# A change to a kernel

A Trainium2 kernel in raw Bass. Each change is traced through the code before it is run; then its result is given, and at the end why.

## The inputs

From the reference program:

~~~python
D_MODEL = 1024
BATCH = 1
SEQ = 1024
DEPTH = 1
DEC_BATCH = 1
DEC_SEQ = 64
PAST_LEN = 512
CHUNK = 64
EPS = 1e-6
SSD_HEADS = 8
SSD_HEAD_DIM = 64
SSD_INNER = SSD_HEADS * SSD_HEAD_DIM
SSD_GROUPS = 2
SSD_STATE = 64
CONV_W = 4
CONV_CH = SSD_INNER + 2 * SSD_GROUPS * SSD_STATE
FOX_HEADS = 4
FOX_HEAD_DIM = 64
FOX_INNER = FOX_HEADS * FOX_HEAD_DIM
FOX_BLOCK = 128
MLP_GROUPS = 4
MLP_GROUP_DIM = 64
MLP_INNER = MLP_GROUPS * MLP_GROUP_DIM
MLP_CHUNK = 128
D_MIX = SSD_INNER + FOX_INNER + MLP_INNER
PROJ_SIZES = (SSD_INNER, CONV_CH, SSD_HEADS, FOX_INNER, FOX_INNER, FOX_INNER, FOX_HEADS, MLP_INNER, MLP_INNER)
D_PROJ = SSD_INNER + CONV_CH + SSD_HEADS + 3 * FOX_INNER + FOX_HEADS + 2 * MLP_INNER
PEER_HEADS = 8
PEER_KEYS = 128
PEER_EXPERTS = PEER_KEYS * PEER_KEYS
PEER_D_KEY = 256
PEER_TOPK = 16
PEER_BLOCK = 256
kernel_name = "hymba_ssd_fox_chunkmlp_peer_stream_step"
~~~

The reference program's inputs, by name, type and shape:

~~~text
x_prompt: float32 [1, 1024, 1024]
x_sample: float32 [1, 64, 1024]
c_prompt: float32 [1, 1024]
c_sample: float32 [1, 1024]
cache_fox_k: float32 [1, 1, 512, 4, 64]
cache_fox_v: float32 [1, 1, 512, 4, 64]
cache_fox_logf: float32 [1, 1, 512, 4]
state_ssm: float32 [1, 1, 8, 64, 64]
state_conv: float32 [1, 1, 3, 768]
norm1_g: float32 [1, 1024]
norm2_g: float32 [1, 1024]
w_ada: float32 [1, 1024, 6144]
b_ada: float32 [1, 6144]
w_in: float32 [1, 1024, 2572]
conv_w: float32 [1, 4, 768]
conv_b: float32 [1, 768]
dt_bias: float32 [1, 8]
a_log: float32 [1, 8]
d_skip: float32 [1, 8]
ssd_norm_g: float32 [1, 512]
q_norm_g: float32 [1, 64]
k_norm_g: float32 [1, 64]
fgate_b: float32 [1, 4]
w_s: float32 [1, 4, 128, 128]
b_s: float32 [1, 4, 128]
w_out: float32 [1, 1024, 1024]
peer_wq: float32 [1, 1024, 2048]
peer_keys: float32 [1, 8, 2, 128, 128]
peer_u: float32 [1, 16384, 1024]
peer_v: float32 [1, 16384, 1024]
~~~

## The kernel

This version passes the check below. Parts that the changes do not touch are left out, as marked.

~~~python
from contextlib import ExitStack
import concourse.bass as bass
from concourse import mybir
F32 = mybir.dt.float32
U32 = mybir.dt.uint32
ALU = mybir.AluOpType
ACT = mybir.ActivationFunctionType
X = mybir.AxisListType.X
P = 128
DM = 1024
KD = DM // P
SEQ, TS, PAST = 1024, 64, 512
NT = SEQ // P
NPAST = PAST // P
EPS = 1e-6
H, HD, G, NS = 8, 64, 2, 64
SI = H * HD
NB = 6
FH, FD = 4, 64
CB = 48
GONE = -1e30
AUG = 97
PH, PK, TK = 8, 128, 16
NSLOT = PH * TK
RING = 8
BATCH = 4
C_XBC, C_Z, C_QK, C_UM, C_VFD = 0, 768, 1280, 1792, 2304
DPROJ = 2572
N_VFD = 268
S_BIAS, S_SIGN, S_ALOG, S_DSKIP, S_GSSD, S_GQ, S_GK, S_BS = 0, 12, 24, 32, 40, 552, 616, 680
class Chain:
    def __init__(self, eng, sem):
        self.eng, self.sem, self.base, self.n = eng, sem, 0, 0
    def __call__(self, ins):
        ins.then_inc(self.sem, 1)
        self.n += 1
        self.eng.wait_ge(self.sem, self.base + self.n)
    def loop(self, i, per, first):
        self.base, self.n = i * per + first, 0
def prev(eng, sem, value):
    if not isinstance(value, int) or value > 0:
        eng.wait_ge(sem, value)
def build(nc, a, o, stop_after=None):
    with ExitStack() as ctx:
        sems = {}
        def sb(name, shape, dt=F32):
            return ctx.enter_context(nc.sbuf_tensor(name, shape, dt))
        def sem(name):
            if name not in sems:
                sems[name] = ctx.enter_context(nc.semaphore(name))
            return sems[name]
        bank = [ctx.enter_context(nc.psum_tensor(f"bank{i}", [P, 512], F32)) for i in range(8)]
        xmid = nc.dram_tensor("xmid", [SEQ + P, DM], F32).ap()
        ident, ones, upto, after = (sb(n, [P, P]) for n in ("ident", "ones", "upto", "after"))
        maskq = sb("maskq", [P, P])
        small = sb("small", [P, 684])
        modc = sb("modc", [P, CB, 2])
        gain1, gain2 = sb("gain1", [P, KD, 2]), sb("gain2", [P, KD, 2])
        badac, n1c, n2c = sb("badac", [P, CB]), sb("n1c", [P, KD]), sb("n2c", [P, KD])
        silc = sb("silc", [P, KD, 2])
        aneg = sb("aneg", [P, H])
        s_const, s_smallin, s_silc, s_mod, s_init = (sem(n) for n in ("consts", "small_in", "silu_c", "mod", "init"))
        dchain, achain, pchain = sem("dve_chain"), sem("act_chain"), sem("pool_chain")
        N_KEYS = 2 * PH * PK
        shared = sb("shared", [P, KD * DPROJ])
        wqT = shared[:, 0:2 * PH * DM].rearrange("p (a n) -> p a n", n=DM)
        keysT = shared[:, 2 * PH * DM:2 * PH * DM + N_KEYS]
        PA = ExitStack()
        def sa(name, shape, dt=F32):
            return PA.enter_context(nc.sbuf_tensor(name, shape, dt))
        with PA:
            win = shared[:, :].rearrange("p (k n) -> p k n", k=KD)
            wout = sa("wout", [P, KD, DM])
            wada = wout[:, :, :].rearrange("p k (b n) -> p b k n", b=2)
            kh = sa("kh", [P, FH, SEQ])
            vh = sa("vh", [P, NT, FH, FD + 1])
            g1row = sa("g1row", [P, 2, DM])
            wsT, bsT = sa("wsT", [P, 4, P]), sa("bsT", [P, 4])
            cwc, cbc = sa("cwc", [P, NB, 4]), sa("cbc", [P, NB])
            xt = sa("xt", [P, DM])
            xn = sa("xn", [P, DM])
            hT = sa("hT", [P, KD, P])
            xbc = sa("xbc", [P, NB, P + 3])
            xc = sa("xc", [P, NB, P])
            zs = sa("zs", [P, SI])
            um = sa("um", [P, 512])
            xtok = sa("xtok", [P, 640])
            sq = um
            mod_row = (xtok[0:2, 0:512], um[0:2, :])
            qa, ka = sa("qa", [P, FH, AUG]), sa("ka", [P, FH, AUG])
            kc, qT = sa("kc", [P, FH, P]), sa("qT", [P, FH, P])
            vt = sa("vt", [P, FH, FD + 1])
            E = sa("E", [P, H * P])
            cbm = sa("cbm", [P, G, P])
            xdt = sa("xdt", [P, SI])
            xde = sa("xde", [P, SI])
            st = sa("st", [P, SI])
            y, y2 = xdt, xde
            pT = sa("pT", [P, 9, P])
            segr = pT[:, 0:H, :].rearrange("p h n -> p (h n)")
# ... lines 101 to 116 left out
            FIRST = lambda n: isinstance(n, int) and n == 0
            T_OF = lambda n: TS if FIRST(n) else P
            SHORT, LONG = NPAST, NT
            assert SHORT < NT - 1
            @block.sync
            def _(sp):
# ... lines 123 to 125 left out
                def ada(c):
                    sp.dma_start(wada[:, c % 2], wv[:, :, 512 * c:512 * c + 512]).then_inc(sem(f"ada_in{c % 2}"), 16)
# ... lines 128 to 145 left out
                def stores(n, T, kd, vd, fdst, xrow, xsrc, xnext):
                    prev(sp, sem("xmid_ready"), n)
                    sp.dma_start(xt[0:T, :], xsrc).then_inc(sem("x_again"), 16)
                    if xnext is not None:
                        sp.wait_ge(sem("xT"), n + 1)
                        sp.dma_start(xn[:, :], xnext).then_inc(sem("x_in"), 16)
# ... lines 152 to 170 left out
                sp.dma_start(o["conv_s"], xbc[:, :, 0:3]).then_inc(sem("state_stored"), 16)
                with sp.Fori(0, NT - 1) as t:
                    rows = bass.ds(t * P, P)
                    stores(t + 1, P, o["kp"][rows, :], o["vp"][rows, :], o["fp"][rows, :], xmid[rows, :], a["x_prompt"][rows, :], a["x_prompt"][bass.ds(t * P + P, P), :])
                rows = slice(SEQ - P, SEQ)
                stores(NT, P, o["kp"][rows, :], o["vp"][rows, :], o["fp"][rows, :], xmid[rows, :], a["x_prompt"][rows, :], None)
                sp.wait_ge(sem("state"), NT + 1)
                for g in range(G):
                    sp.dma_start(o["ssm_p"][64 * g:64 * g + 64, :], st[64 * g:64 * g + 64, 256 * g:256 * g + 256]).then_inc(sem("state_stored"), 16)
                sp.wait_ge(sem("conv_hist"), NT + 1)
                sp.dma_start(o["conv_p"], xbc[:, :, 0:3]).then_inc(sem("state_stored"), 16)
                for name, times in (("k_stored", NT + 1), ("v_stored", NT + 1), ("f_stored", NT + 1), ("xmid_stored", NT + 1),
                                    ("state_stored", 6), ("vn_stored", 1)):
                    sp.wait_ge(sem(name), 16 * times)
            @block.gpsimd
            def _(pool):
# ... lines 187 to 189 left out
                for tile, cmp, fill, step, chan in ((ident, ALU.not_equal, 1.0, -1, 1), (upto, ALU.is_ge, 0.0, 1, -1), (after, ALU.is_gt, 0.0, -1, 1),
                                                    (maskq, ALU.is_ge, GONE, -1, 1)):
                    last = pool.affine_select(out=tile[:, :], in_=tile[:, :], pattern=[[step, P]], compare_op=cmp, fill=fill, base=0, channel_multiplier=chan)
                last.then_inc(s_const, 1)
                pool.memset(vh[:, :, :, :], 0.0).then_inc(pchain, 1)
# ... lines 195 to 207 left out
            def _(pe):
                def mod_turned(c):
                    if c == 0:
                        pe.wait_ge(s_const, 1)
                    pe.wait_ge(sem("mod_row"), c + 1)
                    for b in range(4):
                        mm = pe.transpose(bank[2][:, 2 * (4 * c + b):2 * (4 * c + b) + 2], mod_row[c % 2][:, b * P:(b + 1) * P], ident[0:2, 0:2])
                    mm.then_inc(sem("mod_turned"), 1)
# ... lines 216 to 224 left out
                def turn(out, src, w):
                    return pe.transpose(out, src, ident[0:w, 0:w])
                def x_turned(n):
                    T = T_OF(n)
                    pe.wait_ge(sem("xn"), n + 1)
                    prev(pe, sem("y_gated"), n)
                    for k in range(KD):
                        mm = turn(bank[k // 4][:, (k % 4) * P:(k % 4) * P + T], xn[0:T, k * P:(k + 1) * P], T)
                    mm.then_inc(sem("xT"), 1)
# ... lines 234 to 251 left out
                def tile(n, HT, last=False):
                    T = T_OF(n)
                    pe.wait_ge(sem("hT_dve"), n + 1)
                    pe.wait_ge(sem("hT_act"), n + 1)
                    if FIRST(n):
                        pe.wait_ge(sem("w_in"), 16)
                    else:
# ... lines 259 to 266 left out
                    prev(pe, sem("pT_exp"), n * 24)
                    if FIRST(n):
                        pe.wait_ge(sem("past_kept"), NPAST)
                    for bk, col, w, name in ((7, C_VFD, N_VFD, "vfd_mm"), (5, C_QK, 512, "qk_mm"), (4, C_Z, 512, "z_mm"), (6, C_UM, 512, "um_mm")):
# ... lines 271 to 298 left out
                    pe.wait_ge(sem("qT"), 2 * n + 1)
                    if not FIRST(n):
                        pe.wait_ge(sem("hist_kept"), n)
                        pe.wait_ge(sem("hist_reset"), 1)
# ... lines 303 to 328 left out
                    HB = HT // 4
# ... lines 330 to 343 left out
                    def weigh(h):
                        pe.wait_ge(sem("pT_exp"), n * 24 + 6 * (h + 1))
                        probs, own = ((pT, pT[:, 8, :]), (pT2, pown))[h % 2]
                        for j in range(HT):
                            pe.matmul(bank[2][0:T, h * 65:h * 65 + 65], probs[:, j, 0:T], vh[:, j, h, :], start=(j == 0), stop=False)
                        pe.matmul(bank[2][0:T, h * 65:h * 65 + 65], own[0:T, 0:T], vt[0:T, h, :], start=False, stop=True).then_inc(sem("pv"), 1)
# ... lines 350 to 358 left out
                    for half, ready in enumerate(("mix_y", "fox_out")):
# ... lines 360 to 362 left out
                        mm.then_inc(sem("mixT_mm"), 1)
                        if not last and half == 0:
                            x_turned(n + 1)
                    pe.wait_ge(sem("state"), n + 1)
                    if FIRST(n):
                        pe.wait_ge(sem("w_out"), 16)
                    for half in range(2):
# ... lines 370 to 375 left out
                with pe.Fori(0, SHORT) as t:
                    tile(t + 1, SHORT)
                with pe.Fori(SHORT, NT - 1) as t:
                    tile(t + 1, LONG)
                tile(NT, LONG, last=True)
            @block.scalar
            def _(act):
# ... lines 383 to 387 left out
                def power(out, src, mean_of, done):
                    then(act.activation(out, src, ACT.Ln, scale=1.0 / mean_of, bias=EPS))
                    act.activation(out, out, ACT.Exp, scale=-0.5).then_inc(sem(done), 1)
                def x_gained(n):
                    T = T_OF(n)
                    act.wait_ge(sem("xT"), n + 1)
                    prev(act, sem("um_mm"), n)
                    ci = 1 if FIRST(n) else 0
                    if FIRST(n):
                        act.wait_ge(s_mod, 1)
                    for k in range(4, 8):
                        ins = act.activation(hT[:, k, 0:T], bank[1][:, (k - 4) * P:(k - 4) * P + T], ACT.Identity, scale=gain1[:, k, ci:ci + 1], bias=modc[:, k, ci:ci + 1])
                    ins.then_inc(sem("hT_act"), 1)
# ... lines 401 to 414 left out
                def tile(n, HT, keep_at, last=False):
                    T = T_OF(n)
# ... lines 417 to 451 left out
                    HB = HT // 4
                    per = 24 // (4 * (HB + 1))
                    for h in range(FH):
                        for c in range(HB + 1):
                            i = h * (HB + 1) + c
                            bk = 5 + (c + 1) % 3 if HB == 2 else (5, 6)[c == 0]
                            act.wait_ge(sem("key_scores"), n * 24 + (i + 1) * per)
                            if h > 1 and c == 0:
                                act.wait_ge(sem("pv"), n * 4 + h - 1)
# ... lines 461 to 465 left out
                            else:
                                ins = act.activation((pT[0:T, 8, 0:T], pown[0:T, 0:T])[h % 2], bank[bk][0:T, 0:T], ACT.Exp)
                            ins.then_inc(sem("pT_exp"), per)
                        if h == 2:
                            act.wait_ge(sem("v_var"), n + 1)
                            act.wait_ge(sem("y_gated"), n + 1)
                            then(act.activation(y2[0:T, :], y[0:T, :], ACT.Square, accum_out=ysum[0:T, :]))
                            norms = [(vr[0:T, :], var[0:T, :], 64, "v_rstd"), (yr[0:T, :], ysum[0:T, :], SI, "y_sq")]
                            if not last:
                                act.wait_ge(sem("x_in"), 16 * n + 32)
                                prev(act, sem("xmid_stored"), n * 16)
# ... lines 477 to 480 left out
                            for out, _, _, done in norms:
                                act.activation(out, out, ACT.Exp, scale=-0.5).then_inc(sem(done), 1)
                    if keep_at is not None:
                        act.wait_ge(sem("pv"), n * 4 + 4)
                        act.activation(kh[0:AUG, :, bass.ds(keep_at * P, P)], kc[0:AUG, :, :], ACT.Copy)
# ... lines 486 to 488 left out
                    for half in range(2):
                        act.wait_ge(sem("mixT_mm"), 2 * n + half + 1)
                        act.activation(mixT[:, 4 * half:4 * half + 4, 0:T], bank[6 + half][:, :].rearrange("p (j n) -> p j n", j=4)[:, :, 0:T], ACT.Copy).then_inc(sem("mixT"), 1)
                    if not last:
                        x_gained(n + 1)
                start = then.n
                tile(0, NPAST, None)
                per = then.n - start
                for tiles, HT in (((0, SHORT), SHORT), ((SHORT, NT - 1), LONG)):
                    with act.Fori(*tiles) as t:
                        then.loop(t, per, start + per)
                        tile(t + 1, HT, t)
                then.base, then.n = 0, start + per * NT
                tile(NT, LONG, NT - 1, last=True)
            @block.vector
            def _(dve):
                then = Chain(dve, dchain)
                def bc(ap, shape):
                    return ap.broadcast_to(shape)
                dve.wait_ge(s_smallin, 16 * 17)
                dve.wait_ge(sem("mod_turned"), 12)
                then(dve.tensor_tensor(modc[:, :, :], bank[2][:, 0:96].rearrange("p (b c) -> p b c", c=2), bc(badac[:, :].rearrange("p (b c) -> p b c", c=1), [P, CB, 2]), ALU.add))
                for gain, nrm, at in ((gain1, n1c, 8), (gain2, n2c, 32)):
                    then(dve.tensor_scalar(gain[:, :, :], modc[:, at:at + KD, :], 1.0, None, ALU.add))
                    then(dve.tensor_tensor(gain[:, :, :], gain[:, :, :], bc(nrm[:, :].rearrange("p (b c) -> p b c", c=1), [P, KD, 2]), ALU.mult))
                then(dve.memset(fcar[:, :], 0.0))
                dve.sem_inc(s_mod, 1)
                def x_scaled(n):
                    T = T_OF(n)
                    dve.wait_ge(sem("rstd"), n + 1)
                    dve.tensor_scalar(xn[0:T, :], xn[0:T, :], rstd[0:T, 0:1], None, ALU.mult).then_inc(sem("xn"), 1)
                def x_gained(n):
                    T = T_OF(n)
                    ci = 1 if FIRST(n) else 0
                    dve.wait_ge(sem("xT"), n + 1)
                    prev(dve, sem("um_mm"), n)
                    for k in range(4):
                        ins = dve.tensor_scalar(hT[:, k, 0:T], bank[0][:, k * P:k * P + T], gain1[:, k, ci:ci + 1], modc[:, k, ci:ci + 1], ALU.mult, ALU.add)
                    ins.then_inc(sem("hT_dve"), 1)
# ... lines 528 to 530 left out
                for i in range(2 * KD):
                    if i >= 2:
                        dve.wait_ge(sem("gate_row"), i - 1)
                    dve.tensor_scalar(diag[:, i % 2, :], ident[:, :], modc[:, 16 + i % KD, i // KD:i // KD + 1], None, ALU.mult).then_inc(sem("diag"), 1)
                dve.wait_ge(sem("gate_row"), 2 * KD)
                for i in range(4):
                    then(dve.tensor_copy(g1row[:, i // 2, 512 * (i % 2):512 * (i % 2) + 512], bank[2 + i][:, :]))
                dve.nop().then_inc(sem("setup_read"), 1)
                dve.wait_ge(sem("a_exp"), 1)
                then(dve.tensor_scalar(aneg[:, :], aneg[:, :], -1.0, None, ALU.mult))
                then(dve.tensor_tensor(wsT[:, :, :], wsT[:, :, :], bc(upto[:, :].rearrange("p (g n) -> p g n", g=1), [P, 4, P]), ALU.mult))
                then(dve.tensor_scalar(small[:, S_GQ:S_GQ + FD], small[:, S_GQ:S_GQ + FD], FD ** -0.5, None, ALU.mult))
                dve.wait_ge(s_init, 2)
                dve.wait_ge(s_mod, 1)
# ... lines 545 to 553 left out
                def tile(n, HT, last=False):
                    T = T_OF(n)
                    smp = FIRST(n)
                    ci = 1 if smp else 0
                    dve.wait_ge(sem("xbc_copied"), n + 1)
# ... lines 559 to 573 left out
                    prev(dve, sem("v_stored"), n * 16)
                    if not smp:
                        dve.wait_ge(sem("pv"), n * 4)
                        dve.wait_ge(sem("hist_kept"), n)
# ... lines 578 to 580 left out
                    prev(dve, sem("f_stored"), n * 16)
                    dve.tensor_scalar(lg[0:T, 0:FH], dtc[0:T, 0:FH], -1.0, None, ALU.mult)
                    dve.tensor_tensor(lg[0:T, FH:12], dtc[0:T, FH:12], aneg[0:T, :], ALU.mult).then_inc(sem("lg"), 1)
                    dve.wait_ge(sem("lg"), n + 1)
# ... lines 585 to 632 left out
                    dve.wait_ge(sem("qT"), 2 * n + 1)
                    dve.tensor_scalar(qa[0:T, :, 96], mx[0:T, :], -1.0, None, ALU.mult).then_inc(sem("q_max"), 1)
                    dve.wait_ge(sem("um_gelu"), n + 1)
                    g3 = lambda ap: ap.rearrange("p (h d) -> p h d", d=64)
                    gc = lambda ap: bc(ap.rearrange("p (h d) -> p h d", d=1), [T, 4, 64])
                    then(dve.tensor_reduce(mu[0:T, :], g3(um[0:T, 256:512]), X, ALU.add))
                    then(dve.tensor_scalar(mu[0:T, :], mu[0:T, :], 1.0 / 64, None, ALU.mult))
                    then(dve.tensor_tensor(g3(cen[0:T, :]), g3(um[0:T, 256:512]), gc(mu[0:T, :]), ALU.subtract))
                    if not smp:
                        dve.wait_ge(sem("vn_stored"), 16)
                    prev(dve, sem("mlp_mm"), n)
# ... lines 644 to 666 left out
                    dve.tensor_tensor(g3(vn[0:T, :]), g3(cen[0:T, :]), gc(vr[0:T, :]), ALU.mult).then_inc(sem("vn"), 1)
                    if not last:
                        x_scaled(n + 1)
                    dve.wait_ge(sem("mlp_mm"), n + 1)
# ... lines 671 to 675 left out
                    dve.tensor_tensor(g3(mix[0:T, 512:768]), o3[:, :, 0:FD], gc(rden[0:T, :]), ALU.mult).then_inc(sem("fox_out"), 1)
                    if not last:
                        x_gained(n + 1)
                    dve.wait_ge(sem("x_again"), 16 * n + 16)
# ... lines 680 to 684 left out
                tile(0, NPAST)
                per = then.n - first
                dve.wait_ge(sem("state_stored"), 48)
                dve.wait_ge(sem("y_mm"), 1)
# ... lines 689 to 694 left out
                start = then.n
                for tiles, HT in (((0, SHORT), SHORT), ((SHORT, NT - 1), LONG)):
                    with dve.Fori(*tiles) as t:
                        then.loop(t, per, start)
                        tile(t + 1, HT)
                then.base, then.n = 0, start + per * (NT - 1)
                tile(NT, LONG, last=True)
        with ExitStack() as PB:
            def sp_(name, shape, dt=F32):
                return PB.enter_context(nc.sbuf_tensor(name, shape, dt))
# ... lines 705 to 709 left out
            h2p, xp = sp_("h2p", [P, DM]), sp_("xp", [P, DM])
            dg = sp_("dg", [P, RING, P])
            yout = sp_("yout", [P, DM])
            mrow = [rows[:, 0, :], yout[:, :], rows[:, 1, :], xp[:, :], rows[:, 2, :], rows[:, 3, :]]
# ... lines 714 to 721 left out
            eidx = sp_("eidx", [P, NSLOT], U32)
            dots, ge = sp_("dots", [P, NSLOT]), sp_("ge", [P, NSLOT])
            gsum = sp_("gsum", [P, PH])
            ss2, rs2 = sp_("ss2", [P, 1]), sp_("rs2", [P, 1])
            block = PB.enter_context(nc.Block())
            TB = lambda n: TS if isinstance(n, int) and n == 0 else P
            SLOTS = lambda n: NSLOT // 2 if isinstance(n, int) and n == 0 else NSLOT
            BEFORE = lambda n: n * NSLOT - NSLOT // 2 if not isinstance(n, int) or n else 0
            NSTAGE = 32
            AT_SQUARE, AT_H2, AT_TURN, AT_TURNED, AT_S, AT_COPY, AT_TOP, AT_CAND = 2, 3, 4, 5, range(6, 14), (8, 10, 12, 14), (9, 11, 13, 15), 16
            AT_BEST, AT_E2, AT_GATES, AT_EARLY = 21, 22, 23, 24
            FIRST = lambda n: isinstance(n, int) and n == 0
            heads = lambda n: PH // 2 if FIRST(n) else PH
            FOLDS = (0, 1, 2, 3, 8, 9, 10, 11, 4, 5, 6, 7, 12, 13, 14, 15)
            AFTER_TURN, AFTER_S = 9, (11, 12, 15, 15)
            QUARTER = lambda n, c: (0, 2, 1, 3)[c] if FIRST(n) else c
            S_BANK = lambda n, c: 4 + c % 2 if FIRST(n) else 2 + c
            TURN_BANK = lambda n: 6 if FIRST(n) else 0
            def row_source(i):
                r, k = divmod(i, KD)
                r = (1, 3, 0, 2, 4, 5)[r]
                return (gain2[:, k, r % 2:r % 2 + 1], modc[:, 24 + k, r % 2:r % 2 + 1], modc[:, 40 + k, r % 2:r % 2 + 1])[r // 2]
            def row_part_of(i):
                r, k = divmod(i, KD)
                return mrow[(1, 3, 0, 2, 4, 5)[r]][:, 512 * (k // 4):512 * (k // 4) + 512]
            def stages(n, j):
                m = NSTAGE * BATCH // SLOTS(n)
                return range(j * m, (j + 1) * m)
            @block.sync
            def _(sp):
                def load(n, src):
                    prev(sp, sem("x_taken"), n)
                    sp.dma_start(xm[:, :], src).then_inc(sem("xm_in"), 16)
                def store(n, dst):
                    sp.wait_ge(sem("y_ready"), n + 1)
                    sp.dma_start(dst, yout[0:TB(n), :]).then_inc(sem("y_stored"), 16)
                for half in (slice(0, TS), slice(TS, P)):
                    sp.dma_start(xm[half, :], xmid[SEQ:SEQ + TS, :]).then_inc(sem("xm_in"), 16)
                load(1, xmid[0:P, :])
                store(0, o["ys"])
                with sp.Fori(0, NT - 1) as t:
                    load(t + 2, xmid[bass.ds(t * P + P, P), :])
                    store(t + 1, o["yp"][bass.ds(t * P, P), :])
                store(NT, o["yp"][SEQ - P:SEQ, :])
                sp.wait_ge(sem("y_stored"), 16 * (NT + 1))
            @block.gpsimd
            def _(pool):
                pool.iota(iota[:, :], [[1, TK]], base=0, channel_multiplier=0, allow_small_or_imprecise_dtypes=True)
                pool.memset(zero[:, :], 0.0).then_inc(sem("iota"), 1)
                def peer(n):
                    at = NSLOT - SLOTS(n)
                    for k in range(SLOTS(n)):
                        if k == 0:
                            pool.wait_ge(sem("routed_early"), n + 1)
                            pool.sem_inc(sem("pool_fence"), 1)
                        if k == NSLOT // 2:
                            pool.wait_ge(sem("routed"), n + 1)
                            pool.sem_inc(sem("pool_fence"), 1)
                        pool.wait_ge(sem("slot_free"), BEFORE(n) + k + 1)
                        pool.sem_inc(sem("pool_fence"), 1)
                        pool.indirect_dma_start(ring[:, k % RING, :], None, a["uv"], bass.IndirectOffsetOnAxis(eidx[:, at + k:at + k + 1], 0)).then_inc(sem(f"landed{k % RING}"), 16)
                peer(0)
                with pool.Fori(0, NT) as t:
                    peer(t + 1)
            @block.tensor
            def _(pe):
                def row_part(i):
                    pe.wait_ge(sem("diag2"), i + 1)
                    if i >= 8:
                        pe.wait_ge(sem("row2_read"), i // 4 - 1)
                    pe.matmul(bank[6 + (i // 4) % 2][:, P * (i % 4):P * (i % 4) + P], ones[:, :], dg[:, i % 2, :], start=True, stop=True).then_inc(sem("row2"), 1)
                def front(n, stage):
                    if stage == AT_TURN:
                        pe.wait_ge(sem("h2"), n + 1)
                        prev(pe, sem("h2T"), n)
                        for k in range(KD):
                            mm = pe.transpose(bank[TURN_BANK(n) + k // 4][:, (k % 4) * P:(k % 4) * P + P], h2[:, k * P:(k + 1) * P], ident[:, :])
                        mm.then_inc(sem("h2T_mm"), 1)
                    if stage in AT_S:
                        c, half = divmod(AT_S.index(stage), 2)
                        pe.wait_ge(sem("h2T"), n + 1)
                        prev(pe, sem("s_copied"), n * 4 - 4 + c + 1 if not FIRST(n) else c - 1)
                        q = QUARTER(n, c)
                        for k in range(4 * half, 4 * half + 4):
                            mm = pe.matmul(bank[S_BANK(n, c)][:, :], h2T[:, k, 0:P], wk[:, k, 512 * q:512 * q + 512], start=(k == 0), stop=(k == KD - 1))
                        if half:
                            mm.then_inc(sem("s_mm"), 1)
                def peer(n, j):
                    T = TB(n)
                    if j == 0:
                        prev(pe, sem("y_ready"), n)
                        for c in range(2):
                            pe.matmul(bank[6 + c][0:T, :], zero[:, 0:T], rows[:, 0, 0:512], start=True, stop=False)
                    pe.wait_ge(sem("dg"), BEFORE(n) // BATCH + j + 1)
                    for k in range(j * BATCH, (j + 1) * BATCH):
                        for c in range(2):
                            mm = pe.matmul(bank[6 + c][0:T, :], dg[:, k % RING, 0:T], ring[:, k % RING, DM + 512 * c:DM + 512 * c + 512],
                                           start=False, stop=(k == SLOTS(n) - 1))
                        mm.then_inc(sem("slot_free"), 1)
                def both(n):
                    for j in range(SLOTS(n) // BATCH):
                        peer(n, j)
                        for stage in stages(n, j):
                            front(n + 1, stage)
                pe.wait_ge(sem("keys_in"), 16)
                pe.wait_ge(sem("wq_in"), 16)
                for at, i in enumerate(FOLDS):
                    b = 2 * (at % 2)
                    if at >= 2:
                        pe.wait_ge(sem("folded"), at - 1)
                    for k in range(KD):
                        mm = pe.matmul(bank[b + k // 4][:, (k % 4) * P:(k % 4 + 1) * P], wqT[:, i, k * P:(k + 1) * P], cand[:, i * PK:(i + 1) * PK], start=True, stop=True)
                    mm.then_inc(sem("fold"), 1)
                    if at < KD:
                        row_part(2 * at)
                        row_part(2 * at + 1)
                    if at == AFTER_TURN:
                        front(0, AT_TURN)
                    for c in range(4):
                        if at == AFTER_S[c]:
                            pe.wait_ge(sem("folded"), 4 * c + 4)
                            front(0, AT_S[2 * c])
                            front(0, AT_S[2 * c + 1])
                for i in range(2 * KD, 6 * KD):
                    row_part(i)
                pe.wait_ge(sem("row2_read"), 12)
                pe.wait_ge(sem("iota"), 1)
                pe.sem_inc(sem("slot_free"), RING)
                both(0)
                with pe.Fori(0, NT - 1) as t:
                    both(t + 1)
                for j in range(NSLOT // BATCH):
                    peer(NT, j)
            @block.scalar
            def _(act):
                then = Chain(act, sem("act_chain2"))
                def front(n, stage):
                    if stage == AT_SQUARE:
                        act.wait_ge(sem("xm_in"), 16 * n + 32)
                        prev(act, sem("h2T_mm"), n)
                        prev(act, sem("h2_taken"), n)
                        then(act.activation(h2[:, :], xm[:, :], ACT.Square, accum_out=ss2[:, :]))
                        then(act.activation(rs2[:, :], ss2[:, :], ACT.Ln, scale=1.0 / DM, bias=EPS))
                        act.activation(rs2[:, :], rs2[:, :], ACT.Exp, scale=-0.5).then_inc(sem("rs2"), 1)
                    if stage == AT_TURNED:
                        act.wait_ge(sem("h2T_mm"), n + 1)
                        prev(act, sem("s_mm"), n * 4)
                        for c in range(2):
                            ins = act.activation(h2T[:, 4 * c:4 * c + 4, 0:P], bank[TURN_BANK(n) + c][:, :].rearrange("p (j n) -> p j n", j=4), ACT.Copy)
                        ins.then_inc(sem("h2T"), 1)
                    if stage in AT_COPY:
                        c = AT_COPY.index(stage)
                        act.wait_ge(sem("s_mm"), n * 4 + c + 1)
                        prev(act, sem("routed"), n)
                        part, at = (slice(0, P), c) if not FIRST(n) else (slice(TS * (c % 2), TS * (c % 2) + TS), c // 2)
                        act.activation(s[part, 512 * at:512 * at + 512], bank[S_BANK(n, c)][part, :], ACT.Copy).then_inc(sem("s_copied"), 1)
                    if stage == AT_E2:
                        act.wait_ge(sem("best"), n + 1)
                        act.activation(gk[:, 0:heads(n), :], gk[:, 0:heads(n), :], ACT.Exp).then_inc(sem("gk_exp"), 1)
                def peer(n, j):
                    act.wait_ge(sem("dots"), BEFORE(n) // BATCH + j + 1)
                    act.activation(ge[:, j * BATCH:(j + 1) * BATCH], dots[:, j * BATCH:(j + 1) * BATCH], ACT.Gelu_apprx_tanh).then_inc(sem("gelu"), 1)
                def both(n):
                    for j in range(SLOTS(n) // BATCH):
                        peer(n, j)
                        for stage in stages(n, j):
                            front(n + 1, stage)
# ... lines 889 to 901 left out
                for i in range(2 * KD, 6 * KD):
                    if i == 2 * KD:
                        act.wait_ge(sem("diag2"), i)
                    act.wait_ge(sem("row2"), i - 1)
                    act.activation(dg[:, i % 2, :], ident[:, :], ACT.Identity, scale=row_source(i)).then_inc(sem("diag2"), 1)
                    if i % 4 == 3:
                        act.wait_ge(sem("row2"), i + 1)
# ... lines 909 to 911 left out
                done = then.n
                with act.Fori(0, NT - 1) as t:
                    then.loop(t, 2, done)
                    both(t + 1)
                for j in range(NSLOT // BATCH):
                    peer(NT, j)
            @block.vector
            def _(dve):
                then = Chain(dve, sem("dve_chain2"))
                def fence():
                    dve.sem_inc(sem("dve_fence"), 1)
                for i in range(2 * KD):
                    if i >= 2:
                        dve.wait_ge(sem("row2"), i - 1)
                    dve.tensor_scalar(dg[:, i % 2, :], ident[:, :], row_source(i), None, ALU.mult).then_inc(sem("diag2"), 1)
                    if i % 4 == 3:
                        dve.wait_ge(sem("row2"), i + 1)
# ... lines 929 to 935 left out
                    for half in (slice(0, 8), slice(8, 16)):
                        for i in range(count):
                            ins = dve.max(v[:, at + i, half], seg[i])
                        then(ins)
                        fence()
                        for i in range(count):
                            ins = dve.max_index(ix[:, at + i, half], v[:, at + i, half], seg[i])
                        if half.start == 0:
                            for i in range(count):
                                ins = dve.match_replace(seg[i], v[:, at + i, half], seg[i], 2 * GONE)
                        then(ins)
                        fence()
                def front(n, stage):
                    smp, hn = FIRST(n), heads(n)
                    ci = 1 if smp else 0
                    if stage == AT_H2:
                        dve.wait_ge(sem("rs2"), n + 1)
                        then(dve.scalar_tensor_tensor(h2[:, :], xm[:, :], rs2[:, 0:1], mrow[ci][:, :], ALU.mult, ALU.mult))
                        dve.tensor_tensor(h2[:, :], h2[:, :], mrow[2 + ci][:, :], ALU.add).then_inc(sem("h2"), 1)
                    if stage in AT_TOP[:hn // 2]:
                        c = AT_TOP.index(stage)
                        dve.wait_ge(sem("s_copied"), 2 * c + 2 if smp else n * 4 + c + 1)
                        fence()
                        top16((tv, ti), s, 4 * c, 4, PK)
                    if stage == AT_CAND:
                        pair = tv[:, 0:2 * hn].rearrange("p (h i) a -> p h i a", i=2)
                        then(dve.tensor_tensor(cand[:, 0:hn * TK * TK].rearrange("p (h a b) -> p h a b", h=hn, a=TK),
                                               pair[:, :, 0, :].unsqueeze(3).broadcast_to([P, hn, TK, TK]), pair[:, :, 1, :].unsqueeze(2).broadcast_to([P, hn, TK, TK]), ALU.add))
                        fence()
                        then(dve.tensor_copy(tf[:, 0:2 * hn], ti[:, 0:2 * hn]))
                        fence()
                    if stage in range(AT_CAND + 1, AT_CAND + 1 + hn // 2):
                        top16((bs, bp), cand, 2 * (stage - AT_CAND - 1), 2, TK * TK)
                    if stage in (AT_BEST, AT_E2):
                        if stage == AT_BEST:
                            dve.tensor_tensor(gk[:, 0:hn], bs[:, 0:hn], bs[:, 0:hn, 0:1].broadcast_to([P, hn, TK]), ALU.subtract).then_inc(sem("best"), 1)
                        for e, (op, val), i in (((e1, (ALU.logical_shift_right, 4), 0),) if stage == AT_BEST else ((e2, (ALU.bitwise_and, 15), 1),)):
                            then(dve.tensor_scalar(bpa[:, 0:hn], bp[:, 0:hn], val, None, op))
                            then(dve.tensor_copy(af[:, 0:hn], bpa[:, 0:hn]))
                            oh = s[:, 0:hn * TK * TK].rearrange("p (h a b) -> p h a b", h=hn, a=TK)
                            then(dve.tensor_tensor(s[:, 0:hn * TK * TK].rearrange("p (a b) -> p a b", b=TK), af[:, 0:hn].rearrange("p h k -> p (h k)").unsqueeze(2).broadcast_to([P, hn * TK, TK]),
                                                   iota[:, :].unsqueeze(1).broadcast_to([P, hn * TK, TK]), ALU.is_equal))
                            pair = tf[:, 0:2 * hn].rearrange("p (h i) a -> p h i a", i=2)
                            then(dve.tensor_tensor(oh, oh, pair[:, :, i, :].unsqueeze(2).broadcast_to([P, hn, TK, TK]), ALU.mult))
                            then(dve.tensor_reduce(e[:, 0:hn], oh, X, ALU.add))
                    if stage == AT_GATES:
                        dve.wait_ge(sem("gk_exp"), n + 1)
                        then(dve.tensor_reduce(gsum[:, 0:hn], gk[:, 0:hn], X, ALU.add))
                        then(dve.reciprocal(gsum[:, 0:hn], gsum[:, 0:hn]))
                        then(dve.tensor_tensor(gk[:, 0:hn], gk[:, 0:hn], gsum[:, 0:hn].unsqueeze(2).broadcast_to([P, hn, TK]), ALU.mult))
                        then(dve.scalar_tensor_tensor(e1[:, 0:hn], e1[:, 0:hn], float(PK), e2[:, 0:hn], ALU.mult, ALU.add))
                    if stage == AT_EARLY and smp:
                        dve.tensor_copy(eidx[:, NSLOT // 2:], e1[:, 0:hn].rearrange("p h k -> p (h k)")).then_inc(sem("routed_early"), 1)
                    elif stage == AT_EARLY:
                        half = NSLOT // 2
                        dve.tensor_copy(eidx[:, 0:half], e1[:, 0:hn].rearrange("p h k -> p (h k)")[:, 0:half]).then_inc(sem("routed_early"), 1)
                def hand_over(n):
                    half = NSLOT // 2
                    if FIRST(n):
                        dve.sem_inc(sem("routed"), 1)
                    else:
                        dve.tensor_copy(eidx[:, half:], e1[:, :, :].rearrange("p h k -> p (h k)")[:, half:]).then_inc(sem("routed"), 1)
                    dve.tensor_copy(h2p[:, :], h2[:, :]).then_inc(sem("h2_taken"), 1)
                    dve.tensor_copy(gp[:, 0:heads(n)], gk[:, 0:heads(n)])
                    dve.tensor_copy(xp[:, :], xm[:, :]).then_inc(sem("x_taken"), 1)
                    dve.wait_ge(sem("x_taken"), n + 1)
                def peer(n, j):
                    T = TB(n)
                    token = twice if T == TS else ident
                    for k in range(j * BATCH, (j + 1) * BATCH):
                        sl = k % RING
                        dve.wait_ge(sem(f"landed{sl}"), (BEFORE(n) // RING + k // RING + 1) * 16)
                        ins = dve.tensor_tensor_reduce(ring[:, sl, 0:DM], ring[:, sl, 0:DM], h2p[:, :], 1.0, 0.0, ALU.mult, ALU.add, dots[:, k:k + 1])
                    ins.then_inc(sem("dots"), 1)
                    dve.wait_ge(sem("gelu"), BEFORE(n) // BATCH + j + 1)
                    for k in range(j * BATCH, (j + 1) * BATCH):
                        ins = dve.tensor_scalar(dg[:, k % RING, 0:T], token[:, 0:T], ge[:, k:k + 1], gp[:, :, :].rearrange("p h k -> p (h k)")[:, k:k + 1], ALU.mult, ALU.mult)
                    ins.then_inc(sem("dg"), 1)
                def finish(n):
                    T = TB(n)
                    ci = 1 if T == TS else 0
                    dve.wait_ge(sem("slot_free"), BEFORE(n) + SLOTS(n) + RING)
                    prev(dve, sem("y_stored"), n * 16)
                    for c in range(2):
                        ins = dve.tensor_tensor(yout[0:T, 512 * c:512 * c + 512], bank[6 + c][0:T, :], mrow[4 + ci][0:T, 512 * c:512 * c + 512], ALU.mult)
                    then(ins)
                    dve.tensor_tensor(yout[0:T, :], yout[0:T, :], xp[0:T, :], ALU.add).then_inc(sem("y_ready"), 1)
                def both(n):
                    for j in range(SLOTS(n) // BATCH):
                        peer(n, j)
                        for stage in stages(n, j):
                            front(n + 1, stage)
                    finish(n)
                    dve.wait_ge(sem("y_ready"), n + 1)
                    hand_over(n + 1)
                for stage in range(NSTAGE):
                    front(0, stage)
                hand_over(0)
                dve.wait_ge(sem("row2_read"), 12)
                start = then.n
                both(0)
                per = then.n - start
                start = then.n
                with dve.Fori(0, NT - 1) as t:
                    then.loop(t, per, start)
                    both(t + 1)
                for j in range(NSLOT // BATCH):
                    peer(NT, j)
                then.base, then.n = 0, start + per * (NT - 1)
                finish(NT)
def kernel(**x):
    import numpy as np
    import concourse.bacc as bacc
    from concourse.bass_utils import run_bass_kernel_spmd
    w = {k: np.asarray(v)[0] if k not in ("x_prompt", "x_sample", "c_prompt", "c_sample") else np.asarray(v) for k, v in x.items()}
    fold = lambda v: v.reshape(-1, P).T
    sizes = (SI, 768, H, 256, 256, 256, FH, 256, 256)
    z, xbc, dt, q, k, v, f, u, vm = np.split(w["w_in"], np.cumsum(sizes)[:-1], axis=1)
    one, zero = np.ones(1, np.float32), np.zeros(1, np.float32)
    row = np.concatenate([w["fgate_b"], w["dt_bias"], -one.repeat(FH), one.repeat(H), w["a_log"], w["d_skip"], w["ssd_norm_g"], w["q_norm_g"], w["k_norm_g"], zero.repeat(4)])
    arrays = {
        "x_prompt": w["x_prompt"][0], "x_sample": w["x_sample"][0],
        "c": np.stack([w["c_prompt"][0], w["c_sample"][0]]).reshape(2, KD, P).transpose(2, 1, 0),
        "w_ada": w["w_ada"], "b_ada": fold(w["b_ada"]), "norm1": fold(w["norm1_g"]), "norm2": fold(w["norm2_g"]),
        "small": np.broadcast_to(row, (P, row.size)),
        "w_in": np.concatenate([xbc, z, q, k, u, vm, v, f, dt], axis=1), "w_out": w["w_out"],
        "w_s": w["w_s"].transpose(2, 0, 1), "b_s": w["b_s"].T,
        "conv_w": w["conv_w"].reshape(4, NB, P).transpose(2, 1, 0), "conv_b": fold(w["conv_b"]),
        "past_k": w["cache_fox_k"][0].reshape(PAST, 256), "past_v": w["cache_fox_v"][0].reshape(PAST, 256), "past_f": w["cache_fox_logf"][0],
        "conv0": w["state_conv"][0].reshape(3, NB, P).transpose(2, 1, 0),
        "ssm0": w["state_ssm"][0].reshape(G, 4, HD, NS).transpose(0, 3, 1, 2).reshape(G * NS, 4 * HD),
        "wqT": w["peer_wq"].reshape(DM, 2 * PH, P).transpose(2, 1, 0), "keysT": w["peer_keys"].reshape(2 * PH, PK, P).transpose(2, 0, 1),
        "uv": np.concatenate([w["peer_u"], w["peer_v"]], axis=1),
    }
    outs = {"yp": (SEQ, DM), "ys": (TS, DM), "kp": (SEQ, 256), "vp": (SEQ, 256), "fp": (SEQ, FH), "ssm_p": (P, 256), "conv_p": (P, NB, 3),
            "ks": (TS, 256), "vs": (TS, 256), "fs": (TS, FH), "ssm_s": (P, 256), "conv_s": (P, NB, 3), "mlpv": (TS, 256)}
    arrays = {n: np.ascontiguousarray(v) for n, v in arrays.items()}
    nc = bacc.Bacc("TRN2", target_bir_lowering=False, num_devices=1)
    a = {n: nc.dram_tensor(f"in_{n}", v.shape, F32, kind="ExternalInput").ap() for n, v in arrays.items()}
    o = {n: nc.dram_tensor(f"out_{n}", s, F32, kind="ExternalOutput").ap() for n, s in outs.items()}
    build(nc, a, o)
    r = run_bass_kernel_spmd(nc, [{f"in_{n}": v for n, v in arrays.items()}], core_ids=[0]).results[0]
    g = {n: r[f"out_{n}"] for n in outs}
    ssm = lambda s: s.reshape(G, NS, 4, HD).transpose(0, 2, 3, 1).reshape(1, 1, H, HD, NS)
    conv = lambda s: s.transpose(2, 1, 0).reshape(1, 1, 3, 768)
    heads = lambda s: s.reshape(1, 1, -1, FH, FD)
    return (g["yp"][None], g["ys"][None], heads(g["kp"]), heads(g["vp"]), g["fp"][None, None], ssm(g["ssm_p"]), conv(g["conv_p"]),
            heads(g["ks"]), heads(g["vs"]), g["fs"][None, None], ssm(g["ssm_s"]), conv(g["conv_s"]), g["mlpv"][None, None])
~~~

## The check

Each version is built for the chip and then run in the instruction-level simulator with its race detector on. The run must end, and the outputs must be finite and agree with the reference within bounds. A version can fail by a data race, a semaphore race, a deadlock, NaN or inf, wrong values, a read of memory that it has not written, or a refusal by the build. The simulator fills memory that was never written with NaN and refuses most reads of bytes that still belong to an earlier tile. The race detector takes semaphore waits and drains, with what follows from them, as order. Queue order serves between TensorE's matmuls and transposes, except in the row-tile case below; on another engine it does not order a compute instruction's write after an earlier compute instruction's read, whatever the distance. It also counts as data races, when nothing orders them, two engines on one PSUM bank and 32-partition quadrant, reads included; two matmuls from different row tiles of one tiling mode into one bank and quadrant; and two Pool instructions in which different Q7 cores both read or both write the same 16 partitions, the cores being counted from each operand's start partition. A wait on an engine's compute instruction covers its earlier compute instructions. Most reads of SBUF or PSUM bytes last written under another tensor's name are refused, padding included.

## Change 1, to the kernel above

~~~diff
--- before.py
+++ after.py
@@ -17,7 +17,7 @@
 SI = H * HD
 NB = 6
 FH, FD = 4, 64
-CB = 48
+CB = 6 * KD
 GONE = -1e30
 AUG = 97
 PH, PK, TK = 8, 128, 16
@@ -40,7 +40,7 @@
 def prev(eng, sem, value):
     if not isinstance(value, int) or value > 0:
         eng.wait_ge(sem, value)
-def build(nc, a, o, stop_after=None):
+def build(nc, a, o):
     with ExitStack() as ctx:
         sems = {}
         def sb(name, shape, dt=F32):
@@ -809,7 +809,7 @@
                 def peer(n, j):
                     T = TB(n)
                     if j == 0:
-                        prev(pe, sem("y_ready"), n)
+                        prev(pe, sem("sum_read"), n)
                         for c in range(2):
                             pe.matmul(bank[6 + c][0:T, :], zero[:, 0:T], rows[:, 0, 0:512], start=True, stop=False)
                     pe.wait_ge(sem("dg"), BEFORE(n) // BATCH + j + 1)
@@ -990,6 +990,9 @@
                         half = NSLOT // 2
                         dve.tensor_copy(eidx[:, 0:half], e1[:, 0:hn].rearrange("p h k -> p (h k)")[:, 0:half]).then_inc(sem("routed_early"), 1)
                 def hand_over(n):
+                    if not FIRST(n):
+                        dve.wait_ge(sem("dots"), BEFORE(n) // BATCH)
+                        dve.wait_ge(sem("dg"), BEFORE(n) // BATCH)
                     half = NSLOT // 2
                     if FIRST(n):
                         dve.sem_inc(sem("routed"), 1)
@@ -997,6 +1000,7 @@
                         dve.tensor_copy(eidx[:, half:], e1[:, :, :].rearrange("p h k -> p (h k)")[:, half:]).then_inc(sem("routed"), 1)
                     dve.tensor_copy(h2p[:, :], h2[:, :]).then_inc(sem("h2_taken"), 1)
                     dve.tensor_copy(gp[:, 0:heads(n)], gk[:, 0:heads(n)])
+                def x_handed_over(n):
                     dve.tensor_copy(xp[:, :], xm[:, :]).then_inc(sem("x_taken"), 1)
                     dve.wait_ge(sem("x_taken"), n + 1)
                 def peer(n, j):
@@ -1018,19 +1022,22 @@
                     prev(dve, sem("y_stored"), n * 16)
                     for c in range(2):
                         ins = dve.tensor_tensor(yout[0:T, 512 * c:512 * c + 512], bank[6 + c][0:T, :], mrow[4 + ci][0:T, 512 * c:512 * c + 512], ALU.mult)
-                    then(ins)
+                    ins.then_inc(sem("sum_read"), 1)
+                    dve.wait_ge(sem("sum_read"), n + 1)
                     dve.tensor_tensor(yout[0:T, :], yout[0:T, :], xp[0:T, :], ALU.add).then_inc(sem("y_ready"), 1)
                 def both(n):
                     for j in range(SLOTS(n) // BATCH):
                         peer(n, j)
                         for stage in stages(n, j):
                             front(n + 1, stage)
+                    hand_over(n + 1)
                     finish(n)
                     dve.wait_ge(sem("y_ready"), n + 1)
-                    hand_over(n + 1)
+                    x_handed_over(n + 1)
                 for stage in range(NSTAGE):
                     front(0, stage)
                 hand_over(0)
+                x_handed_over(0)
                 dve.wait_ge(sem("row2_read"), 12)
                 start = then.n
                 both(0)
@@ -1041,7 +1048,6 @@
                     both(t + 1)
                 for j in range(NSLOT // BATCH):
                     peer(NT, j)
-                then.base, then.n = 0, start + per * (NT - 1)
                 finish(NT)
 def kernel(**x):
     import numpy as np
~~~

### Trace

1. Hunks in order.
 - `CB = 6 * KD`: a constant used in shapes of `modc` and `badac`.
 - `build` loses `stop_after`.
 - PE `peer`, `j == 0`: waits `sum_read` instead of `y_ready` before zeroing banks 6 and 7.
 - `hand_over` gains waits on `dots` and `dg` for n > 0; it touches `eidx`, `h2p`, `gp`.
 - The `xp` copy and the `x_taken` wait move to `x_handed_over`.
 - `finish`: the chain step becomes an increment of `sum_read` and a wait on it.
 - `both`: `hand_over(n + 1)` moves before `finish(n)`; `x_handed_over(n + 1)` follows the `y_ready` wait. Setup calls both for 0.
 - The chain reset before `finish(NT)` goes away.

2. Constants. KD = 1024 // 128 = 8, defined above `CB`, so CB stays 48. The only printed call is `build(nc, a, o)`, and no printed line uses `stop_after`. Lines left out cannot be checked for it. Nothing changes here.

3. Are the new wait values in `hand_over` right? `dots` and `dg` each rise once per batch. `both(0)` has SLOTS = 64, so 16 batches; `hand_over(1)` waits for BEFORE(1) // 4 = (128 - 64) // 4 = 16. After `both(1)`, 16 + 32 = 48; `hand_over(2)` waits for (256 - 64) // 4 = 48. In the last loop trip t = 6, `both(7)` ends with `hand_over(8)`: (1024 - 64) // 4 = 240 = 16 + 7 * 32. Each value is exactly the count already issued by DVE itself, so the waits are met and cover every earlier DVE instruction. No later increment can substitute, since DVE issues them itself.

4. Is `h2p` overwritten while tile n still reads it? Its readers are the `tensor_tensor_reduce` instructions on DVE. Queue order would not serve for this write after a read, but the `dots` wait covers the last of them. `gp` is read by `tensor_scalar(dg...)`; the `dg` wait covers that. For tile 0 the reads reach only k 0 to 63, heads 0 to 3, and `hand_over(1)` writes all eight after the same wait. Closed.

5. Is `eidx[:, half:]` overwritten under a gather still in flight? `finish(n)` no longer precedes the write, so its `slot_free` wait is gone from that path. The gathers of tile n read `eidx` and increment `landed{k % RING}`. DVE waits for the full 16 per gather in `peer` for every slot before its reduce: for tile 0, ring slot 7 ends at k = 63, value (0 + 7 + 1) * 16 = 128. The Trainium skill's DMA page says that the full count of 16 means the data has landed, so the index reads are over. Gathers of tile n + 1 that Pool may issue early use k < 64, hence the other half, because at `k == NSLOT // 2` Pool waits for `routed` at its count plus one. The `routed` increment sits on the copy that writes the half. Closed.

6. Are the sources ready? `h2` for n + 1 was written by DVE at AT_H2, `e1` and `gk` at AT_GATES, all before the last `dg`; the `dg` wait makes them visible. For `hand_over(0)` the added waits are skipped; the chain waits of AT_GATES follow AT_H2's instruction and cover h2, e1 and gk.

7. Does signalling `h2_taken` and `routed` earlier release a writer too soon? ACT overwrites `h2` for front(n + 2) only inside its own `both(n + 1)`, after `h2_taken` reaches n + 2, which is on the copy reading `h2`. The PE transpose's read is covered by ACT's `h2T_mm` wait. ACT writes `s` for front(n + 2) after `routed` n + 2; DVE's last read of `s`, the reduce at AT_E2, is chained before that copy. The `gp` copy has no increment, and a later AT_BEST writes `gk`: the `sum_read`, `y_ready` and `x_taken` waits come between and cover it. Closed.

8. Is `xp` safe? `finish(n)` reads `xp` in the add that increments `y_ready`. DVE waits `y_ready >= n + 1` and only then does `x_handed_over(n + 1)` write `xp`. This is why the copy was split off; moving it along with `hand_over` would have put the next tile's rows into the sum. `x_taken` after it is n + 2, matching its wait, and orders the copy before `finish(n + 1)`. SP's next load of `xm` still follows `x_taken`, and ACT's Square read is ordered through `rs2`. At setup, `mrow[3]` is `xp` itself; `x_handed_over(0)` overwrites it after front(0)'s chained stages, which cover the AT_H2 read. Closed.

9. PSUM. PE tile 0 has no wait by `prev`. For tile 1 it waits `sum_read >= 1`, given by `finish(0)`'s second multiply; completion of the second covers the first, so both bank 6 and bank 7 reads are over before `start=True` writes. Tile 8 waits 8, given by `finish(7)`. `y_ready` came later, after an add that reads only SBUF, so no bank access loses protection. DVE's `finish(n)` still waits `slot_free` for BEFORE + SLOTS + 8: 72 for tile 0, 200 for tile 1, so all matmuls into the banks have completed. PE's front(n + 1) by then uses banks 0 to 5. Closed.

10. Could PE, released earlier, touch SBUF too soon? Its accumulation waits `dg`, whose first write for tile n + 1 comes after `x_handed_over`. The opening matmuls read `zero` and `rows`, which only setup writes. Harmless.

11. `yout`: multiplies increment `sum_read`; DVE waits n + 1 (one increment per finish) before the in-place add. The next tile's multiply follows the `y_ready` wait and `y_stored`. For NT the wait is 9, after nine finishes. Sound.

12. Chain counts. `per` is measured from `both(0)`, now one smaller, and the loop body has the same chain steps: a full front for n + 1. `start` is re-read after `both(0)`. After the loop, `peer(NT)` and `finish(NT)` use no chain step, so dropping the reset leaves no stale wait. 

13. Deadlock? DVE's hand-over waits are on its own finished work; `finish(n)` needs PE's tile n, which needs only `dg` already issued and `sum_read` n. PE's tile n + 1 needs `finish(n)`. Pool's `routed` arrives earlier than before. No cycle.

14. Forecast: every early write has a wait covering its readers. The riskiest is the write of `eidx[:, half:]` before `finish(n)`, closed by the `landed` waits in `peer`. The remaining doubt lies in omitted lines; a pass is expected.

Verdict before the run: it passes the check (chance of passing: 94 in 100).

### Result

The version passed the check.

## Why change 1 passed

A near version failed with a data race:

~~~text
RaceCondition: Single-core race (core 0)
WRITE(gp) without proper synchronization with prior op READ(gp) which is DVE instruction #1241, but this WRITE is only synchronized with DVE instructions through #1240.
Prior Instruction I-6740 : DVE TensorScalarPtr wait:S[gelu]>=16 out=[dt.float32@dg_set+512:[[1024, 128], [1, 64]]] in=[dt.float32@twice_set:[[64, 128], [1, 64]], dt.float32@ge_set+60:[[128, 128], [1, 1]], dt.float32@gp_set+60:[[128, 128], [1, 1]]] op0=AluOpType.mult reverse0=False op1=AluOpType.mult reverse1=False apply_transpose=False is_tensor_scalar_addr=False is_scalar_tensor_tensor=False is_tensor_tensor_scan=False negate_second_output=False 
[cut]
~~~

From that version to this one:

~~~diff
--- before.py
+++ after.py
@@ -18,5 +18,5 @@
 NB = 6
 FH, FD = 4, 64
-CB = 48
+CB = 6 * KD
 GONE = -1e30
 AUG = 97
@@ -41,5 +41,5 @@
     if not isinstance(value, int) or value > 0:
         eng.wait_ge(sem, value)
-def build(nc, a, o, stop_after=None):
+def build(nc, a, o):
     with ExitStack() as ctx:
         sems = {}
@@ -991,4 +991,7 @@
                         dve.tensor_copy(eidx[:, 0:half], e1[:, 0:hn].rearrange("p h k -> p (h k)")[:, 0:half]).then_inc(sem("routed_early"), 1)
                 def hand_over(n):
+                    if not FIRST(n):
+                        dve.wait_ge(sem("dots"), BEFORE(n) // BATCH)
+                        dve.wait_ge(sem("dg"), BEFORE(n) // BATCH)
                     half = NSLOT // 2
                     if FIRST(n):
@@ -1046,5 +1049,4 @@
                 for j in range(NSLOT // BATCH):
                     peer(NT, j)
-                then.base, then.n = 0, start + per * (NT - 1)
                 finish(NT)
 def kernel(**x):
~~~

The easiest place to break was `gp` in `hand_over`, now run before `finish(n)`. In the original order, `finish`'s `slot_free` wait and the `y_ready` wait stood between tile n's last `tensor_scalar(dg...)` and the `gp` copy. Moving the copy ahead of them leaves only DVE queue order, and by the check's stated rule that does not order a write after an earlier read.

The near version shows exactly this. Its unordered READ(gp) is #1241, with `ge_set+60`, `gp_set+60` and `wait:S[gelu]>=16`: k = 60, the first gate multiply of tile 0's sixteenth batch. Synchronization through #1240 likely ends at the last reduce, because the `gelu` wait follows ACT's wait on `dots`. That also explains why the earlier `h2p` write was not reported. No later stage helps: tile 0's last batch is followed by stages 30 and 31, which hold no printed work.

The line that closes it is `dve.wait_ge(sem("dg"), BEFORE(n) // BATCH)`: 16 in `hand_over(1)`, 240 in `hand_over(8)`. `dg` rises on the batch's last multiply, which covers the earlier ones. The added `dots` wait is implied by the `gelu` wait. `xp` stays safe because its copy remains after `y_ready`. Whether the near version would go wrong on a chip: not run.

The trace in hindsight. The forecast was right. Step 4 decided it: it asked about `gp` and closed it with the `dg` wait, the line the near version lacks.

Step 13 is false in "which needs only `dg` already issued and `sum_read` n": PE's `both(n)` also runs `front(n + 1, stage)` between batches, waiting on `h2`, `h2T` and `s_copied`. ACT and DVE supply these before DVE reaches `finish(n)`, so no cycle follows.

Step 14 ranks `eidx[:, half:]` as riskiest. The near version makes that write before the `gp` write, and the report names `gp`, which the `landed` waits do not cover.

Step 2 rested partly on left-out lines for `stop_after`; the pass settles that nothing there needed it in this build.

To carry over. When a copy into a buffer is moved ahead of a wait on the same non-TensorE engine, find the last read of that buffer by a compute instruction and require a wait on a semaphore that this read, or a later compute instruction of its engine, increments, or an explicit drain or another wait from which that read's completion follows. A wait that covers an earlier phase of the batch, as `gelu` covers the reduces, does not reach the reads after it.
